# A change to a kernel

A Trainium2 kernel in Tile for eight cores. Each change is traced through the code before it is run; then its result is given, and at the end why.

## The inputs

From the reference program:

~~~python
D_MODEL = 1024
BATCH = 1
SEQ = 1024
DEPTH = 1
ATT_HEADS = 4
ATT_HEAD_DIM = 128
ATT_WIDTH = ATT_HEADS * ATT_HEAD_DIM
IDX_HEADS = 8
IDX_DIM = 64
TOPK_MAX = 256
Q_BLOCK = 128
GLA_HEADS = 4
GLA_DK = 64
GLA_DV = 128
GLA_WIDTH = GLA_HEADS * GLA_DV
GLA_GATE_RANK = 16
GLA_TAU = 16.0
GLA_CHUNK = 64
D_MIX = ATT_WIDTH + GLA_WIDTH
D_FF = ((8 * D_MODEL + 2) // 3 + 255) // 256 * 256
N_MOD = 6
NORM_EPS = 1e-6
IN_SPLITS = (ATT_WIDTH, ATT_WIDTH, ATT_WIDTH,
             IDX_HEADS * IDX_DIM, IDX_DIM, IDX_HEADS,
             GLA_HEADS * GLA_DK, GLA_HEADS * GLA_DK,
             GLA_WIDTH, GLA_WIDTH, GLA_GATE_RANK)
D_IN = sum(IN_SPLITS)
kernel_name = 'hymba_dsa_gla_adaln_block'
_drawn_inputs = setup_float32
def setup_float32(seed: int = 0) -> dict:
    key = jax.random.key(0)
    ks = jax.random.split(key, 16)
    def nrm(k, shape, scale):
        return jax.random.normal(k, shape, jnp.float32) * scale
    return {
        'x': nrm(ks[0], (BATCH, SEQ, D_MODEL), 1.0),
        'c': nrm(ks[1], (BATCH, D_MODEL), 1.0),
        'w_mod': nrm(ks[2], (DEPTH, D_MODEL, N_MOD * D_MODEL), D_MODEL ** -0.5),
        'b_mod': nrm(ks[3], (DEPTH, N_MOD * D_MODEL), 0.02),
        'norm1_g': 1.0 + nrm(ks[4], (DEPTH, D_MODEL), 0.02),
        'w_in': nrm(ks[5], (DEPTH, D_MODEL, D_IN), D_MODEL ** -0.5),
        'w_gate2': nrm(ks[6], (DEPTH, GLA_GATE_RANK, GLA_HEADS * GLA_DK), GLA_GATE_RANK ** -0.5),
        'b_gate2': nrm(ks[7], (DEPTH, GLA_HEADS * GLA_DK), 0.02),
        'att_out_g': 1.0 + nrm(ks[8], (DEPTH, ATT_WIDTH), 0.02),
        'gla_out_g': 1.0 + nrm(ks[9], (DEPTH, GLA_DV), 0.02),
        'w_out': nrm(ks[10], (DEPTH, D_MIX, D_MODEL), D_MIX ** -0.5),
        'norm2_g': 1.0 + nrm(ks[11], (DEPTH, D_MODEL), 0.02),
        'w_gate_up': nrm(ks[12], (DEPTH, D_MODEL, 2 * D_FF), D_MODEL ** -0.5),
        'w_down': nrm(ks[13], (DEPTH, D_FF, D_MODEL), D_FF ** -0.5),
        'final_g': 1.0 + nrm(ks[14], (D_MODEL,), 0.02),
    }
def setup_float32(seed=0):
    import zlib
    import numpy as np
    out = dict(_drawn_inputs(seed))
    spreads = {}
    factors = {'b_gate2': 8.0, 'att_out_g': 7.739, 'gla_out_g': 7.802, 'norm2_g': 4.763, 'final_g': 2.906}
    for name, (base, spread) in spreads.items():
        noise = np.random.default_rng([zlib.crc32(name.encode()), seed]).standard_normal(out[name].shape)
        drawn = base * np.exp(spread * noise) if base else spread * noise
        out[name] = jnp.asarray(drawn.astype(out[name].dtype))
    for name, factor in factors.items():
        out[name] = (out[name] * factor).astype(out[name].dtype)
    return out
def setup_inputs():
    return {k: jnp.asarray(v).astype(jnp.bfloat16) for k, v in setup_float32(0).items()}
~~~

## The kernel

This version passes the check below. Parts that the changes do not touch are left out, as marked.

~~~python
import numpy as np
import concourse.bass as bass
from concourse import mybir
BF = mybir.dt.bfloat16
F32 = mybir.dt.float32
F32R = mybir.dt.float32r
AF = mybir.ActivationFunctionType
OP = mybir.AluOpType
ET = mybir.EngineType
G = [list(range(8))]
EPS = 1e-6
NROUND = 5
# ... lines 13 to 32 left out
def _const_table():
# ... lines 34 to 38 left out
    low = (i[None, :] <= i[:, None]).astype(np.float32)
# ... lines 40 to 47 left out
    rnd = np.zeros((128, 3 * NROUND + 3 + 8), np.float32)
# ... lines 49 to 53 left out
def kernel(tc, ins, outs):
    nc = tc.nc
    out = outs[0]
    V, S, T, P, SY = nc.vector, nc.scalar, nc.tensor, nc.gpsimd, nc.sync
    ct_np = _const_table()
    CW = ct_np.shape[1]
    itab = nc.inline_tensor(np.eye(128, dtype=np.float32))
    ctab = nc.inline_tensor(ct_np)
    ptab = nc.inline_tensor(_core_table())
    with tc.manual_schedule(engines={ET.PE, ET.DVE, ET.Activation, ET.SP}), \
            tc.sbuf_pool(name="sb", bufs=1) as sb, tc.psum_pool(name="ps", bufs=1) as ps:
        def big():
            return ps.tile([128, 1024], F32, name="big", tag="big", bufs=2)
        def sm(shape=(128, 512), dt=F32):
            return ps.tile(list(shape), dt, name="sm", tag="sm", bufs=2)
        def jk():
            return sb.tile([128, 1024], BF, name="junk", tag="junk", bufs=2)
        def wait_for(dma, gate):
            tc.add_manual_dep(dma.ins, gate.ins.name, mybir.DependencyInfo(mybir.DependencyClass.Sync, mybir.DependencyReason.DATA), reason="queue order")
        def allgather(dst, src, stream, gate=False):
            with tc.collective(replica_groups=G, shared_outs=[dst], sems=1, stream=stream) as cc:
                (recv,) = cc.sems
                inc = cc.remote_dma_broadcast_einops(dst, src, remote_sem=recv, repeat="R p f -> S p R f")
                if gate:
                    gt_ = sb.tile([1, 1], F32, name="gate", tag="gate", bufs=2)
# ... lines 79 to 116 stand in the diff
                d = eng.dma_start(out=t[:, a:a + ks, :], in_=src[:, a:a + ks, :])
                if gate is not None and a == 0:
                    wait_for(d, gate)
            return t
        identb = sb.tile([128, 128], BF, name="identb")
        V.tensor_copy(identb[:], identf[:])
        onesb = sb.tile([128, 128], BF, name="onesb")
        P.memset(onesb[:], 1.0)
        qiz = sb.tile([128, 8, 128], F32R, name="qiz", tag="fA")
        V.memset(qiz[:].bitcast(F32), 0.0)
# ... lines 127 to 170 stand in the diff
            ph = sb.tile([128, nb], F32, name=name + "h")
            V.tensor_copy(ph[:], p[:, :, 0])
            o = sb.tile([128, nb], F32, name=name)
            V.tensor_tensor(o[:], ph[:], p[:, :, 1], op=OP.add)
            every = sb.tile([128, 8, nb], F32, name=name + "e")
# ... lines 176 to 192 stand in the diff
        SY.dma_start(out=bg2[:], in_=ins["b_gate2"][0:1, :])
# ... lines 194 to 207 stand in the diff
        A1 = sb.tile([128, 8], F32, name="A1")
        V.tensor_tensor(A1[:], m1f[:, 8:16], vt[:, 16:24], op=OP.add)
        V.scalar_tensor_tensor(A1[:], A1[:], 1.0, vt[:, 56:64], op0=OP.add, op1=OP.mult)
        V.tensor_tensor(sh1[:], m1f[:, 0:8], vt[:, 8:16], op=OP.add)
        hf = sb.tile([128, 8, 128], F32, name="hf", tag="fB")
# ... lines 213 to 257 stand in the diff
                wait_for(d, gate2)
        w_gv = wload(win[:, :, 2632:3144], 8, 512, 2)
        w_k = wload(win[:, :, 512:1024], 8, 512, 2)
        w_v = wload(win[:, :, 1024:1536], 8, 512, 2)
        w_q = wload(win[:, :, 0:512], 8, 512, 2)
        w_go = wload(win[:, :, 3144:3656], 8, 512, 2)
# ... lines 264 to 275 left out
        SY.dma_start(out=fg[:], in_=ins["final_g"][:].unsqueeze(0).to_broadcast([128, 1024]))
        wds = ins["w_down"][0].rearrange("(k p) n -> p k n", p=128)
        wd = [wload(wds[:, k:min(k + 4, 22), :], min(4, 22 - k), 1024, 1) for k in range(0, 22, 4)]
        def proj_t(w, n_):
            p = sm()
            for t in range(n_):
                for k in range(8):
                    T.matmul(p[:, t * 128:(t + 1) * 128], lhsT=w[:, k, t * 128:(t + 1) * 128], rhs=hh[:, k, :], start=(k == 0), stop=(k == 7))
            return p
        def proj(w, n_):
            p = sm((128, n_))
            for k in range(8):
                T.matmul(p[:], lhsT=hh[:, k, :], rhs=w[:, k, 0:n_], start=(k == 0), stop=(k == 7))
            return p
        def vt2():
            v2_p = sm((128, NV - 64), BF)
            T.transpose(v2_p[:], vecs[64:NV, :], identb[64:NV, 64:NV])
# ... lines 293 to 315 stand in the diff
            T.matmul(d_p[:], lhsT=dmat, rhs=az[:], start=False, stop=True)
            ex_p = sm((128, 2, 8))
# ... lines 318 to 333 stand in the diff
        kt = sb.tile([128, 2, 128], BF, name="kt")
        sx = sb.tile([128, 2, 128], F32, name="sx")
# ... lines 336 to 359 stand in the diff
                T.transpose(t_p[:, t * 128:(t + 1) * 128], qe[:, t * 128:(t + 1) * 128], identb[:])
                T.transpose(t_p[:, 256 + t * 128:256 + (t + 1) * 128], ke[:, t * 128:(t + 1) * 128], identb[:])
# ... lines 362 to 367 left out
        def gla_at():
            at_p = sm()
            for h in range(4):
                for c in range(2):
                    T.matmul(at_p[:, h * 128 + c * 64:h * 128 + c * 64 + 64], lhsT=kt[:, h // 2, :], rhs=qz[:, c, h, c * 64:(c + 1) * 64], start=True, stop=True)
# ... lines 373 to 400 stand in the diff
        def mod2_a():
            m2_.append(mod_gemv(wm2, 4, "m2")[0])
# ... lines 403 to 413 left out
        def mod2_c():
            for g, gr in enumerate((g1r, g2r)):
                g_p = big()
                for j in range(2):
# ... lines 418 to 442 stand in the diff
                T.matmul(oh, lhsT=at[:, h, :], rhs=gv[:, h * 128:(h + 1) * 128], start=True, stop=False)
                T.matmul(oh, lhsT=qz[:, 0, h, :], rhs=s0[:, h // 2, :], start=False, stop=False)
                T.matmul(oh, lhsT=qz[:, 1, h, :], rhs=s1[:, h // 2, :], start=False, stop=True)
# ... lines 446 to 455 stand in the diff
            gt_p = sm((128, 512), BF)
            for h in range(4):
                T.transpose(gt_p[:, h * 128:(h + 1) * 128], gl[:, h * 128:(h + 1) * 128], identb[:])
            glT = sb.tile([128, 512], BF, name="glT")
            S.activation(glT[:], gt_p[:], AF.Copy, scale=vt[:, 76:77])
            mx_p = big()
            for j in range(2):
                for k in range(4):
# ... lines 464 to 469 stand in the diff
        def accum(h):
# ... lines 471 to 493 stand in the diff
        ssq = sb.tile([128, 1], F32, name="ssq")
        S.activation(jk()[:], scz[:], AF.Square, accum_out=ssq[:])
        mean = sb.tile([128, 1], F32, name="mean")
# ... lines 497 to 513 stand in the diff
        V.tensor_scalar(zn[:], zf[:], nb[:], -1.0, op0=OP.subtract, op1=OP.mult)
        tau = sb.tile([128, 3], F32, name="tau", tag="tau", bufs=2)
# ... lines 516 to 524 stand in the diff
            for i in range(2):
                V.tensor_scalar(jz[:], zn[:], tau[:, i:i + 1], None, op0=OP.is_le, op1=OP.add, accum_out=cnt[:, i:i + 1])
# ... lines 527 to 536 stand in the diff
            V.scalar_tensor_tensor(Ln[:], mm[:], -d, L[:], op0=OP.mult, op1=OP.add)
# ... lines 538 to 556 stand in the diff
        thr = sb.tile([128, 1], F32, name="thr")
        V.scalar_tensor_tensor(j8[:], rnd[:, 3 * NROUND + 3:3 * NROUND + 11], ix[:], m8[:], op0=OP.is_equal, op1=OP.mult, accum_out=thr[:])
# ... lines 559 to 576 stand in the diff
                for j in range(4):
                    T.matmul(t_p[:, j * 128:(j + 1) * 128], lhsT=pes[h][:, (4 * q + j) * 128:(4 * q + j + 1) * 128], rhs=dgs[h][:], start=True, stop=True)
                if q:
# ... lines 580 to 591 stand in the diff
            V.tensor_scalar(nmx[:], mx[:], -SCL, None, op0=OP.mult)
# ... lines 593 to 621 stand in the diff
        for j in range(2):
            js = slice(j * 512, (j + 1) * 512)
            for k in range(4):
                T.matmul(ma_p[:, js], lhsT=oT[:, k, :], rhs=wo_a[:, k, js], start=(k == 0), stop=(k == 3))
            V.tensor_tensor(x1[:, js], ma_p[:, js], g1r[:, js], op=OP.mult)
            V.scalar_tensor_tensor(x1[:, js], x1[:, js], rho[:], base[:, js], op0=OP.mult, op1=OP.add)
# ... lines 628 to 635 stand in the diff
            qs = slice(q * 512, (q + 1) * 512)
            V.tensor_scalar(xn2[:, qs], x1[:, qs], r2[:], None, op0=OP.mult)
# ... lines 638 to 647 left out
        for f0 in range(0, 22, 4):
            nf = min(4, 22 - f0)
            g_p = big()
            for u_ in range(2):
                for f in range(nf):
                    for k in range(8):
                        T.matmul(g_p[:, u_ * 512 + f * 128:u_ * 512 + (f + 1) * 128], lhsT=wgu[f0 // 4][u_][:, k, f * 128:(f + 1) * 128], rhs=h2[:, k, :], start=(k == 0), stop=(k == 7))
# ... lines 655 to 660 stand in the diff
        def down(f, j):
            js = slice(j * 512, (j + 1) * 512)
# ... lines 663 to 666 left out
        for j in range(2):
# ... lines 668 to 670 left out
            V.tensor_tensor(x2[:, js], y_p[:, js], g2r[:, js], op=OP.mult)
            V.tensor_tensor(x2[:, js], x2[:, js], x1[:, js], op=OP.add)
# ... lines 673 to 680 stand in the diff
            js = slice(j * 512, (j + 1) * 512)
            V.scalar_tensor_tensor(yo[:, js], x2[:, js], r3[:], fg[:, js], op0=OP.mult, op1=OP.mult)
# ... lines 683 to 688 left out
~~~

## The check

Each version is built for the chip and then run in the instruction-level simulator with its race detector on. The run must end, and the outputs must be finite and agree with the reference within bounds. A version can fail by a data race, a semaphore race, a deadlock, NaN or inf, wrong values, a read of memory that it has not written, or a refusal by the build. The simulator fills memory that was never written with NaN and refuses most reads of bytes that still belong to an earlier tile. Tile gives a tile its slot at its first write; tiles of one tag take their slots in the order in which the code first writes them, while other ready work may be reordered; a deadlock over slots is found when the kernel is built.

## Change 1, to the kernel above

~~~diff
--- before.py
+++ after.py
@@ -79,38 +79,37 @@
                     g = tc.keep_in_program_order(P.memset(gt_[:], 0.0))
                 cc.wait_inc(recv, inc, acquire=[dst])
             return g if gate else None
-        def prow(v, n, name):
-            o = sb.tile([128, n], F32, name=name)
-            with tc.high_priority():
-                P.tensor_tensor(o[:], v, pw[:].to_broadcast([128, n]) if n > 1 else pw[:], op=OP.pow)
-            return o
-        pw = sb.tile([128, 1], F32, name="pw")
-        P.memset(pw[:], -0.5)
+        def rsq(o, v, scale=1.0, bias=None):
+            l = sb.tile([128, o.shape[-1]], F32, name="ln", tag=f"ln{o.shape[-1]}", bufs=2)
+            S.activation(l[:], v, AF.Ln, scale=scale, bias=0.0 if bias is None else bias)
+            S.activation(o, l[:], AF.Exp, scale=-0.5)
+        epsc = sb.tile([128, 1], F32, name="epsc")
+        P.memset(epsc[:], EPS)
+        c80 = sb.tile([128, 1], F32, name="c80")
+        P.memset(c80[:], 80.0)
         pid = nc.sync.partition_id()
         x = sb.tile([128, 1024], BF, name="x", tag="x")
         S.dma_start(out=x[:], in_=ins["x"][0])
         identf = sb.tile([128, 128], F32, name="identf")
         S.dma_start(out=identf[:], in_=itab[:, :])
         NV = 77
+        cv = sb.tile([8, 128], BF, name="cv")
+        S.dma_start(out=cv[:], in_=ins["c"][0].rearrange("(b p) -> b p", p=128))
+        S.preload_act_table_set("natural_log_exp_and_others")
         vecs = sb.tile([NV, 128], BF, name="vecs")
-        S.dma_start(out=vecs[0:8, :], in_=ins["c"][0].rearrange("(b p) -> b p", p=128))
+        P.memset(vecs[0:8, :], 0.0)
         S.dma_start(out=vecs[8:56, :], in_=ins["b_mod"][0].rearrange("(b p) -> b p", p=128))
         S.dma_start(out=vecs[56:64, :], in_=ins["norm1_g"][0].rearrange("(b p) -> b p", p=128))
         wm1 = sb.tile([128, 8, 256], BF, name="wm1", tag="w", bufs=NW)
         wmod = ins["w_mod"][0].rearrange("(k p) n -> p k n", p=128)
         for k in range(0, 8, 4):
             SY.dma_start(out=wm1[:, k:k + 4, :], in_=wmod[:, k:k + 4, bass.ds(pid * 256, 256)])
-        SY.dma_start(out=vecs[64:72, :], in_=ins["norm2_g"][0].rearrange("(b p) -> b p", p=128))
-        SY.dma_start(out=vecs[72:76, :], in_=ins["att_out_g"][0].rearrange("(b p) -> b p", p=128))
-        SY.dma_start(out=vecs[76:77, :], in_=ins["gla_out_g"][0:1, :])
         win = ins["w_in"][0].rearrange("(k p) n -> p k n", p=128)
         wi = sb.tile([128, 8, 584], BF, name="wi", tag="kTa")
-        for k in range(0, 4, 2):
+        for k in range(0, 8, 2):
             SY.dma_start(out=wi[:, k:k + 2, :], in_=win[:, k:k + 2, 1536:2120])
+        cst = sb.tile([128, CW], F32, name="cst")
         pt = sb.tile([128, 24], F32, name="pt")
-        SY.dma_start(out=pt[:], in_=ptab[bass.ds(pid * 128, 128), :])
-        cst = sb.tile([128, CW], F32, name="cst")
-        SY.dma_start(out=cst[:], in_=ctab[:, :])
         def wload(src, k, n, ks, eng=SY, gate=None):
             t = sb.tile([128, 4096], BF, name="wc", tag="w", bufs=NW)[:, 0:k * n].rearrange("p (k n) -> p k n", k=k)
             for a in range(0, k, ks):
@@ -127,44 +126,37 @@
         qz = sb.tile([128, 2, 4, 128], BF, name="qz")
         P.memset(qz[:], 0.0)
         st = sb.tile([128, 2, 128], F32, name="st")
-        P.memset(st[:], 0.0)
         tri = cst[:, 0:128]
         dmat = cst[:, 128:256]
         low = cst[:, 256:384]
         sel = cst[:, 384:392]
         rnd = cst[:, 392:392 + 3 * NROUND + 11]
         def warm(n):
-            p = sm()
+            p = big()
             for _ in range(n):
-                T.matmul(p[:], lhsT=identb[:], rhs=x[:, 0:512], start=True, stop=True)
-        vt_p = sm((128, NV), BF)
-        T.transpose(vt_p[:, 0:64], vecs[0:64, :], identb[0:64, 0:64])
-        warm(6)
+                T.matmul(p[:, 0:512], lhsT=identb[:], rhs=x[:, 0:512], start=True, stop=True)
+        c_p = sm((128, 8), BF)
+        T.transpose(c_p[:], cv[:], identb[0:8, 0:8])
+        warm(5)
+        cf = sb.tile([128, 8], F32, name="cf")
+        V.tensor_copy(cf[:], c_p[:])
         c_ = sb.tile([128, 8], F32, name="c_")
-        V.tensor_scalar(c_[:], vt_p[:, 0:8], -80.0, None, op0=OP.max)
-        vt = sb.tile([128, NV], F32, name="vt")
-        V.tensor_copy(vt[:, 0:64], vt_p[:, 0:64])
-        ss1 = sb.tile([128, 1], F32, name="ss1")
+        V.tensor_scalar(c_[:], cf[:], -80.0, None, op0=OP.max)
         ec = sb.tile([128, 8], F32, name="ec")
         S.activation(ec[:], c_[:], AF.Exp, scale=-1.0)
+        ss1 = sb.tile([128, 1], F32, name="ss1")
         S.activation(jk()[:], x[:], AF.Square, accum_out=ss1[:])
         V.tensor_scalar(ec[:], ec[:], 1.0, None, op0=OP.add)
         V.reciprocal(ec[:], ec[:])
         scf = sb.tile([128, 8], F32, name="scf")
-        V.tensor_tensor(scf[:], vt[:, 0:8], ec[:], op=OP.mult)
+        V.tensor_tensor(scf[:], cf[:], ec[:], op=OP.mult)
         chl = sb.tile([128, 8, 2], BF, name="chl")
         V.tensor_copy(chl[:, :, 0], scf[:])
         V.tensor_tensor(chl[:, :, 1], scf[:], chl[:, :, 0], op=OP.subtract)
-        v1 = sb.tile([128, 1], F32, name="v1")
-        V.tensor_scalar(v1[:], ss1[:], 1.0 / 1024, EPS, op0=OP.mult, op1=OP.add)
-        r1 = prow(v1[:], 1, "r1")
-        drf = sb.tile([128, 128], F32, name="drf")
-        V.tensor_scalar(drf[:], identf[:], r1[:], None, op0=OP.mult)
-        drh = sb.tile([128, 2, 128], BF, name="drh")
-        V.tensor_copy(drh[:, 0, :], drf[:])
-        V.tensor_tensor(drh[:, 1, :], drf[:], drh[:, 0, :], op=OP.subtract)
+        r1 = sb.tile([128, 1], F32, name="r1")
+        rsq(r1[:], ss1[:], 1.0 / 1024, epsc[:])
         def mod_gemv(wt, nb, name, gate=False):
-            p = sm((128, nb, 2))
+            p = ps.tile([128, nb, 2], F32, name="mp", tag="acc") if gate else sm((128, nb, 2))
             for b in range(nb):
                 for k in range(8):
                     T.matmul(p[:, b, :], lhsT=wt[:, k, b * 128:(b + 1) * 128], rhs=chl[:, k, :], start=(k == 0), stop=(k == 7))
@@ -176,17 +168,24 @@
             g = allgather(every[:], o[:], name, gate)
             return every, g
         m1, gate1 = mod_gemv(wm1, 2, "m1", True)
-        xt_p = big()
+        drf = sb.tile([128, 128], F32, name="drf")
+        V.tensor_scalar(drf[:], identf[:], r1[:], None, op0=OP.mult)
+        drh = sb.tile([128, 2, 128], BF, name="drh")
+        V.tensor_copy(drh[:, 0, :], drf[:])
+        V.tensor_tensor(drh[:, 1, :], drf[:], drh[:, 0, :], op=OP.subtract)
+        warm(3)
+        xt_p = [sm(), sm()]
         for k in range(8):
             for u in range(2):
-                T.matmul(xt_p[:, k * 128:(k + 1) * 128], lhsT=x[:, k * 128:(k + 1) * 128], rhs=drh[:, u, :], start=(u == 0), stop=(u == 1))
-        warm(3)
-        for k in range(4, 8, 2):
-            d = SY.dma_start(out=wi[:, k:k + 2, :], in_=win[:, k:k + 2, 1536:2120])
-            if k == 4:
-                wait_for(d, gate1)
+                T.matmul(xt_p[k // 4][:, (k % 4) * 128:(k % 4 + 1) * 128], lhsT=x[:, k * 128:(k + 1) * 128], rhs=drh[:, u, :], start=(u == 0), stop=(u == 1))
+        warm(4)
+        SY.dma_start(out=cst[:], in_=ctab[:, :])
+        d = SY.dma_start(out=pt[:], in_=ptab[bass.ds(pid * 128, 128), :])
+        SY.dma_start(out=vecs[64:72, :], in_=ins["norm2_g"][0].rearrange("(b p) -> b p", p=128))
+        SY.dma_start(out=vecs[72:76, :], in_=ins["att_out_g"][0].rearrange("(b p) -> b p", p=128))
+        SY.dma_start(out=vecs[76:77, :], in_=ins["gla_out_g"][0:1, :])
         wlr = sb.tile([128, 8, 16], BF, name="wlr")
-        SY.dma_start(out=wlr[:], in_=win[:, :, 3656:3672])
+        wait_for(SY.dma_start(out=wlr[:], in_=win[:, :, 3656:3672]), gate1)
         wg2 = sb.tile([16, 256], BF, name="wg2")
         SY.dma_start(out=wg2[:], in_=ins["w_gate2"][0])
         bg2 = sb.tile([1, 256], BF, name="bg2")
@@ -194,14 +193,12 @@
         w_gqk = sb.tile([128, 4096], BF, name="wc", tag="w", bufs=NW)[:].rearrange("p (k n) -> p k n", k=8)
         for k in range(0, 4, 2):
             SY.dma_start(out=w_gqk[:, k:k + 2, :], in_=win[:, k:k + 2, 2120:2632])
+        vt = sb.tile([128, NV], F32, name="vt")
+        vt_p = ps.tile([128, 64], BF, name="vtp", tag="acc")
+        T.transpose(vt_p[:], vecs[0:64, :], identb[0:64, 0:64])
+        V.tensor_copy(vt[:, 0:64], vt_p[:])
         wk2 = sb.tile([128, 8, 2, 64], BF, name="wk2", tag="pp", bufs=2)
         V.tensor_copy(wk2[:, 0:4], wi[:, 0:4, 512:576].unsqueeze(2).to_broadcast([128, 4, 2, 64]))
-        m01 = sb.tile([128, 8, 128], BF, name="m01", tag="pp", bufs=2)
-        for j in range(8):
-            V.tensor_scalar(m01[:, j, :], low, pt[:, 16 + j:17 + j], pt[:, 8 + j:9 + j], op0=OP.mult, op1=OP.add)
-        m01 = m01[:].rearrange("p a b -> p (a b)")
-        cmb = sb.tile([128, 1024], BF, name="cmb", tag="cmb")
-        V.tensor_scalar(cmb[:], m01, 1e30, -1e30, op0=OP.mult, op1=OP.add)
         V.tensor_copy(wk2[:, 4:8], wi[:, 4:8, 512:576].unsqueeze(2).to_broadcast([128, 4, 2, 64]))
         m1f = m1[:].rearrange("p r b -> p (r b)")
         sh1 = sb.tile([128, 8], F32, name="sh1")
@@ -213,45 +210,48 @@
         hh = sb.tile([128, 8, 128], BF, name="hh", tag="hh")
         hl = sb.tile([128, 8, 128], BF, name="hl", tag="hl")
         for k in range(4):
-            S.activation(hf[:, k, :], xt_p[:, k * 128:(k + 1) * 128], AF.Identity, scale=A1[:, k:k + 1], bias=sh1[:, k:k + 1])
+            S.activation(hf[:, k, :], xt_p[0][:, k * 128:(k + 1) * 128], AF.Identity, scale=A1[:, k:k + 1], bias=sh1[:, k:k + 1])
         for k in range(4, 8):
-            V.tensor_scalar(hf[:, k, :], xt_p[:, k * 128:(k + 1) * 128], A1[:, k:k + 1], sh1[:, k:k + 1], op0=OP.mult, op1=OP.add)
-        for q, e in ((1, V), (0, V)):
-            s = slice(4 * q, 4 * q + 4)
-            V.tensor_copy(hh[:, s, :], hf[:, s, :])
-            V.tensor_tensor(hl[:, s, :], hf[:, s, :], hh[:, s, :], op=OP.subtract)
-        KO = [4, 5, 6, 7, 0, 1, 2, 3]
-        ki_p = sm((128, 128))
-        n = 0
-        for k in KO:
-            for hx in (hh, hl):
-                T.matmul(ki_p[:], lhsT=wk2[:, k].rearrange("p a b -> p (a b)"), rhs=hx[:, k, :], start=(n == 0), stop=(n == 15))
-                n += 1
+            V.tensor_scalar(hf[:, k, :], xt_p[1][:, (k - 4) * 128:(k - 3) * 128], A1[:, k:k + 1], sh1[:, k:k + 1], op0=OP.mult, op1=OP.add)
+        S.copy(hh[:, 0:4, :], hf[:, 0:4, :])
+        V.tensor_copy(hh[:, 4:8, :], hf[:, 4:8, :])
+        for s_ in (slice(4, 8), slice(0, 4)):
+            V.tensor_tensor(hl[:, s_, :], hf[:, s_, :], hh[:, s_, :], op=OP.subtract)
+        KO = [(u, k) for k0 in (4, 0) for u in (0, 1) for k in range(k0, k0 + 4)]
+        HX = (hh, hl)
+        pa = big()
+        ki_p, wx_p, lr_p = pa[:, 0:128], pa[:, 512:520], pa[0:16, 640:768]
+        for n, (u, k) in enumerate(KO):
+            T.matmul(ki_p, lhsT=wk2[:, k].rearrange("p a b -> p (a b)"), rhs=HX[u][:, k, :], start=(n == 0), stop=(n == 15))
         ki = sb.tile([128, 128], F32R, name="ki")
-        V.tensor_copy(ki[:], ki_p[:])
+        V.tensor_copy(ki[:], ki_p)
         kia = sb.tile([128, 8, 128], F32R, name="kia", tag="kia")
         gate2 = allgather(kia[:], ki[:], "ki", True)
-        wx_p = sm((128, 8))
-        n = 0
-        for k in KO:
-            for hx in (hh, hl):
-                T.matmul(wx_p[:], lhsT=hx[:, k, :], rhs=wi[:, k, 576:584], start=(n == 0), stop=(n == 15))
-                n += 1
+        for n, (u, k) in enumerate(KO):
+            T.matmul(wx_p, lhsT=HX[u][:, k, :], rhs=wi[:, k, 576:584], start=(n == 0), stop=(n == 15))
         wx = sb.tile([128, 8], F32, name="wx")
-        V.tensor_copy(wx[:], wx_p[:])
-        qi_p = sm()
+        V.tensor_copy(wx[:], wx_p)
+        qi_p = [sm(), sm()]
         for t in range(4):
-            n = 0
-            for k in KO:
-                for hx in (hh, hl):
-                    T.matmul(qi_p[:, t * 128:(t + 1) * 128], lhsT=wi[:, k, t * 128:(t + 1) * 128], rhs=hx[:, k, :], start=(n == 0), stop=(n == 15))
-                    n += 1
+            for n, (u, k) in enumerate(KO):
+                T.matmul(qi_p[t // 2][:, (t % 2) * 128:(t % 2 + 1) * 128], lhsT=wi[:, k, t * 128:(t + 1) * 128], rhs=HX[u][:, k, :], start=(n == 0), stop=(n == 15))
         dw = sb.tile([128, 8, 128], F32R, name="dw", tag="fB")
         for h in range(8):
             V.tensor_scalar(dw[:, h, :], identf[:], wx[:, h:h + 1], None, op0=OP.mult)
-        for d in range(2):
-            b0 = slice(64 * d, 64 * d + 64)
-            V.tensor_copy(qiz[b0, d::2, :], qi_p[b0].rearrange("p (t i) -> p t i", t=4))
+        for t2 in range(2):
+            for d in range(2):
+                b0 = slice(64 * d, 64 * d + 64)
+                src = qi_p[t2][b0, 0:256].rearrange("p (t i) -> p t i", t=2)
+                if t2:
+                    V.tensor_copy(qiz[b0, 4 + d::2, :], src)
+                else:
+                    S.copy(qiz[b0, d:4:2, :], src)
+        m01 = sb.tile([128, 8, 128], BF, name="m01", tag="pp", bufs=2)
+        for j in range(8):
+            V.tensor_scalar(m01[:, j, :], low, pt[:, 16 + j:17 + j], pt[:, 8 + j:9 + j], op0=OP.mult, op1=OP.add)
+        m01 = m01[:].rearrange("p a b -> p (a b)")
+        cmb = sb.tile([128, 1024], BF, name="cmb", tag="cmb")
+        V.tensor_scalar(cmb[:], m01, 1e30, -1e30, op0=OP.mult, op1=OP.add)
         for k in range(4, 8, 2):
             d = SY.dma_start(out=w_gqk[:, k:k + 2, :], in_=win[:, k:k + 2, 2120:2632])
             if k == 4:
@@ -293,23 +293,29 @@
             S.copy(vt[:, 64:NV], v2_p[:])
         az = sb.tile([128, 256], F32, name="az")
         rz = sb.tile([128, 256], F32, name="rz")
+        glr = sb.tile([16, 128], BF, name="glr")
+        z_p = []
         def gate_a():
             p = sm((16, 128))
             for k in range(8):
                 T.matmul(p[:], lhsT=wlr[:, k, :], rhs=hh[:, k, :], start=(k == 0), stop=(k == 7))
-            glr = sb.tile([16, 128], BF, name="glr")
             S.copy(glr[:], p[:])
-            z_p = sm((128, 256))
-            T.matmul(z_p[:], lhsT=glr[:], rhs=wg2[:], start=True, stop=False)
-            T.matmul(z_p[:], lhsT=onesb[0:1, :], rhs=bg2[:], start=False, stop=True)
-            S.activation(az[:], z_p[:], AF.Abs)
-            S.activation(rz[:], z_p[:], AF.Relu, scale=-1.0)
+        def gate_a2():
+            z = sm((128, 256))
+            T.matmul(z[:], lhsT=glr[:], rhs=wg2[:], start=True, stop=False)
+            T.matmul(z[:], lhsT=onesb[0:1, :], rhs=bg2[:], start=False, stop=True)
+            z_p.append(z)
+        def gate_a3():
+            S.activation(az[:], z_p[0][:], AF.Abs)
+            S.activation(rz[:], z_p[0][:], AF.Relu, scale=-1.0)
+        def gate_a4():
             S.activation(az[:], az[:], AF.Exp, scale=-1.0)
             S.activation(az[:], az[:], AF.Ln, bias=1.0)
         ep = sb.tile([128, 256], F32, name="ep")
         en = sb.tile([128, 256], F32, name="en")
         ee = sb.tile([128, 2, 8], F32, name="ee")
         kvs = sb.tile([128, 130], F32, name="kvs")
+        gb = {}
         def gate_b():
             d_p = sm((128, 256))
             T.matmul(d_p[:], lhsT=dmat, rhs=rz[:], start=True, stop=False)
@@ -318,16 +324,42 @@
             for t in range(2):
                 T.matmul(ex_p[:, t, :], lhsT=rz[:, t * 128:(t + 1) * 128], rhs=sel, start=True, stop=False)
                 T.matmul(ex_p[:, t, :], lhsT=az[:, t * 128:(t + 1) * 128], rhs=sel, start=False, stop=True)
-            dd = sb.tile([128, 256], F32, name="dd")
-            V.tensor_scalar(dd[:], d_p[:], 960.0, -960.0, op0=OP.min, op1=OP.max)
+            gb["d"], gb["e"] = d_p, ex_p
+        dd = sb.tile([128, 256], F32, name="dd")
+        def gate_b1():
+            V.tensor_scalar(dd[:], gb["d"][:], 960.0, -960.0, op0=OP.min, op1=OP.max)
+        def gate_b2():
             S.activation(ep[:], dd[:], AF.Exp, scale=-1.0 / 16)
             S.activation(en[:], dd[:], AF.Exp, scale=1.0 / 16)
-            S.activation(ee[:, :, 0:6], ex_p[:, :, 0:6], AF.Exp, scale=-1.0 / 16)
-            S.activation(kvs[:, 128:130], ex_p[:, :, 6], AF.Copy, scale=-1.0 / 16)
+            S.activation(ee[:, :, 0:6], gb["e"][:, :, 0:6], AF.Exp, scale=-1.0 / 16)
+            S.activation(kvs[:, 128:130], gb["e"][:, :, 6], AF.Copy, scale=-1.0 / 16)
         qe = sb.tile([128, 256], BF, name="qe")
         ke = sb.tile([128, 256], BF, name="ke")
+        def proj_into(p, w):
+            for k in range(8):
+                T.matmul(p, lhsT=hh[:, k, :], rhs=w[:, k, :], start=(k == 0), stop=(k == 7))
+        def proj_t_into(p, w):
+            for t in range(4):
+                for k in range(8):
+                    T.matmul(p[:, t * 128:(t + 1) * 128], lhsT=w[:, k, t * 128:(t + 1) * 128], rhs=hh[:, k, :], start=(k == 0), stop=(k == 7))
+        pj = {}
+        def proj_a():
+            p = big()
+            pj["gqk"], pj["gv"] = p[:, 0:512], p[:, 512:1024]
+            proj_into(pj["gqk"], w_gqk)
+            proj_into(pj["gv"], w_gv)
+        def proj_b():
+            p = big()
+            pj["k"], pj["v"] = p[:, 0:512], p[:, 512:1024]
+            proj_t_into(pj["k"], w_k)
+            proj_into(pj["v"], w_v)
+        def proj_c():
+            p = big()
+            pj["q"], pj["go"] = p[:, 0:512], p[:, 512:1024]
+            proj_t_into(pj["q"], w_q)
+            proj_into(pj["go"], w_go)
         def gla_qk():
-            gq_p = proj(w_gqk, 512)
+            gq_p = pj["gqk"]
             V.scalar_tensor_tensor(qe[:], gq_p[:, 0:256], 0.125, ep[:], op0=OP.mult, op1=OP.mult)
             V.tensor_tensor(ke[:], gq_p[:, 256:512], en[:], op=OP.mult)
         gv = sb.tile([128, 512], BF, name="gv")
@@ -336,24 +368,25 @@
         tmpu = sb.tile([128, 2, 128], F32, name="tmpu")
         kva = sb.tile([128, 8, 130], F32, name="kva")
         def gla_v():
-            gv_p = proj(w_gv, 512)
-            S.copy(gv[:], gv_p[:])
-        def gla_state():
-            kvb = kvs[:, 0:128].bitcast(BF)
+            S.copy(gv[:], pj["gv"])
+        us = []
+        t3 = sb.tile([128, 2, 128], F32, name="t3")
+        def gla_u():
             for c in range(2):
-                u_p = sm((128, 2, 256))
-                for t in range(2):
-                    T.matmul(u_p[:, t, :], lhsT=ke[c * 64:(c + 1) * 64, t * 128:(t + 1) * 128], rhs=gv[c * 64:(c + 1) * 64, t * 256:(t + 1) * 256], start=True, stop=True)
+                u_p = sm((128, 2, 128))
                 for t in range(2):
                     for h2 in range(2):
-                        r = slice(h2 * 64, (h2 + 1) * 64)
-                        src = u_p[r, t, h2 * 128:(h2 + 1) * 128]
-                        if c == 0:
-                            S.activation(tmpu[r, t, :], src, AF.Copy, scale=ee[r, t, 4:5])
-                            S.activation(sx[r, t, :], src, AF.Copy, scale=ee[r, t, 5:6])
-                        else:
-                            V.scalar_tensor_tensor(kvb[r, t * 128:(t + 1) * 128], src, ee[r, t, 3:4], tmpu[r, t, :], op0=OP.mult, op1=OP.add)
+                        T.matmul(u_p[h2 * 64:(h2 + 1) * 64, t, :], lhsT=ke[c * 64:(c + 1) * 64, t * 128 + h2 * 64:t * 128 + (h2 + 1) * 64], rhs=gv[c * 64:(c + 1) * 64, t * 256 + h2 * 128:t * 256 + (h2 + 1) * 128], start=True, stop=True)
+                us.append(u_p)
+        def gla_s1():
+            for t in range(2):
+                S.activation(tmpu[:, t, :], us[0][:, t, :], AF.Copy, scale=ee[:, t, 4:5])
+                S.activation(t3[:, t, :], us[1][:, t, :], AF.Copy, scale=ee[:, t, 3:4])
+            P.tensor_tensor(kvs[:, 0:128].bitcast(BF).rearrange("p (t v) -> p t v", t=2), tmpu[:], t3[:], op=OP.add)
             allgather(kva[:], kvs[:], "kv")
+        def gla_s2():
+            for t in range(2):
+                S.activation(sx[:, t, :], us[0][:, t, :], AF.Copy, scale=ee[:, t, 5:6])
         def gla_tr():
             t_p = sm((128, 512), BF)
             for t in range(2):
@@ -373,28 +406,29 @@
             V.tensor_tensor(at[:], at_p[:].rearrange("p (h i) -> p h i", h=4), tri.unsqueeze(1).to_broadcast([128, 4, 128]), op=OP.mult)
         sg = sb.tile([128, 512], BF, name="sg")
         eg = sb.tile([128, 512], F32, name="eg")
-        c80 = sb.tile([128, 1], F32, name="c80")
-        P.memset(c80[:], 80.0)
-        def gla_go():
-            go_p = proj(w_go, 512)
-            S.activation(eg[:], go_p[:], AF.Relu, bias=c80[:])
+        def gla_go1():
+            S.activation(eg[:], pj["go"], AF.Relu, bias=c80[:])
+        def gla_go2():
             S.activation(eg[:], eg[:], AF.Exp, scale=-1.0, bias=c80[:])
+        def gla_go3():
             S.activation(eg[:], eg[:], AF.Ln, bias=1.0)
+        def gla_go4():
             S.activation(eg[:], eg[:], AF.Exp, scale=-1.0)
-            V.tensor_tensor(sg[:], go_p[:], eg[:], op=OP.mult)
+        def gla_go5():
+            V.tensor_tensor(sg[:], pj["go"], eg[:], op=OP.mult)
         kT = sb.tile([128, 512], BF, name="kT")
         kTa = sb.tile([128, 8, 512], BF, name="kTa", tag="kTa")
         vv = sb.tile([128, 512], BF, name="vv")
         va = sb.tile([128, 8, 512], BF, name="va", tag="va")
         qT = sb.tile([128, 512], BF, name="qT")
         def att_k():
-            S.copy(kT[:], proj_t(w_k, 4)[:])
+            S.copy(kT[:], pj["k"])
             allgather(kTa[:], kT[:], "k")
         def att_v():
-            S.copy(vv[:], proj(w_v, 512)[:])
+            S.copy(vv[:], pj["v"])
             allgather(va[:], vv[:], "v")
         def att_q():
-            S.copy(qT[:], proj_t(w_q, 4)[:])
+            S.copy(qT[:], pj["q"])
         md = sb.tile([128, 32], F32, name="md")
         A2 = sb.tile([128, 8], F32, name="A2")
         m2_ = []
@@ -418,25 +452,36 @@
                     T.matmul(g_p[:, j * 512:(j + 1) * 512], lhsT=onesb[:], rhs=dga_[0][:, g, 4 * j:4 * j + 4, :].rearrange("p a b -> p (a b)"), start=True, stop=True)
                 S.copy(gr[:], g_p[:])
         gae = sb.tile([128, 2, 8], F32, name="gae")
+        kml = []
         def gla_prefix():
             bsv = kva[:, :, 128:130]
-            ga = sb.tile([128, 2, 8], F32, name="ga")
+            ga = sb.tile([128, 2, 16], F32, name="ga")
+            gc = sb.tile([128, 2, 16], F32, name="gc")
+            P.memset(ga[:], 0.0)
+            P.memset(gc[:], 0.0)
             for t in range(2):
-                P.tensor_tensor(ga[:, t, :], bsv[:, :, t], pt[:, 8:16], op=OP.mult)
-            S.activation(gae[:], ga[:], AF.Exp)
+                P.tensor_tensor(ga[:, t, 0:8], bsv[:, :, t], pt[:, 8:16], op=OP.mult)
+            P.tensor_tensor(gc[:, :, 0:8], ga[:, :, 0:8], ga[:, :, 1:9], op=OP.add)
+            P.tensor_tensor(ga[:, :, 0:8], gc[:, :, 0:8], gc[:, :, 2:10], op=OP.add)
+            P.tensor_tensor(gc[:, :, 0:8], ga[:, :, 0:8], ga[:, :, 4:12], op=OP.add)
+            gx = sb.tile([128, 2, 8], F32, name="gx")
+            S.activation(gx[:], gc[:, :, 1:9], AF.Exp)
+            P.tensor_tensor(gae[:], gx[:], pt[:, 8:16].unsqueeze(1).to_broadcast([128, 2, 8]), op=OP.mult)
             for j in range(7):
-                km = sb.tile([128, 2, 128], F32, name="km", tag="km", bufs=2)
-                P.tensor_tensor(km[:], kva[:, j, 0:128].bitcast(BF).rearrange("p (t v) -> p t v", t=2), pt[:, 8 + j:9 + j].unsqueeze(2).to_broadcast([128, 2, 128]), op=OP.mult)
-                P.tensor_tensor(st[:], st[:], gae[:, :, j:j + 1].to_broadcast([128, 2, 128]), op=OP.mult)
-                P.tensor_tensor(st[:], st[:], km[:], op=OP.add)
+                km = sb.tile([128, 2, 128], F32, name="km", tag="km", bufs=2) if j else st
+                P.tensor_tensor(km[:], kva[:, j, 0:128].bitcast(BF).rearrange("p (t v) -> p t v", t=2), gae[:, :, j:j + 1].to_broadcast([128, 2, 128]), op=OP.mult)
+                if j:
+                    P.tensor_tensor(st[:], st[:], km[:], op=OP.add)
         base = sb.tile([128, 1024], F32, name="base", tag="base")
+        s0 = sb.tile([128, 2, 128], BF, name="s0")
+        s1 = sb.tile([128, 2, 128], BF, name="s1")
+        go_ = {}
+        grs = sb.tile([128, 4], F32, name="grs")
         def gla_out_a():
-            s0 = sb.tile([128, 2, 128], BF, name="s0")
-            s1 = sb.tile([128, 2, 128], BF, name="s1")
             for t in range(2):
-                V.tensor_scalar(s0[:, t, :], st[:, t, :], ee[:, t, 0:1], None, op0=OP.mult)
+                S.activation(s0[:, t, :], st[:, t, :], AF.Copy, scale=ee[:, t, 0:1])
                 V.scalar_tensor_tensor(sx[:, t, :], st[:, t, :], ee[:, t, 2:3], sx[:, t, :], op0=OP.mult, op1=OP.add)
-                V.tensor_scalar(s1[:, t, :], sx[:, t, :], ee[:, t, 1:2], None, op0=OP.mult)
+                S.activation(s1[:, t, :], sx[:, t, :], AF.Copy, scale=ee[:, t, 1:2])
             o_p = sm()
             for h in range(4):
                 oh = o_p[:, h * 128:(h + 1) * 128]
@@ -446,10 +491,10 @@
             gss = sb.tile([128, 4], F32, name="gss")
             for h in range(4):
                 S.activation(jk()[:, 0:128], o_p[:, h * 128:(h + 1) * 128], AF.Square, accum_out=gss[:, h:h + 1])
-            V.tensor_scalar(gss[:], gss[:], 1.0 / 128, EPS, op0=OP.mult, op1=OP.add)
-            grs = prow(gss[:], 4, "grs")
-            return o_p, grs
-        def gla_out_b(o_p, grs):
+            rsq(grs[:], gss[:], 1.0 / 128, epsc[:])
+            go_["o"] = o_p
+        def gla_out_b():
+            o_p = go_['o']
             gl = sb.tile([128, 512], BF, name="gl")
             for h in range(4):
                 V.scalar_tensor_tensor(gl[:, h * 128:(h + 1) * 128], o_p[:, h * 128:(h + 1) * 128], grs[:, h:h + 1], sg[:, h * 128:(h + 1) * 128], op0=OP.mult, op1=OP.mult)
@@ -464,6 +509,7 @@
                     T.matmul(mx_p[:, j * 512:(j + 1) * 512], lhsT=glT[:, k * 128:(k + 1) * 128], rhs=wo_g[:, k, j * 512:(j + 1) * 512], start=(k == 0), stop=(k == 3))
             V.tensor_tensor(base[:], mx_p[:], g1r[:], op=OP.mult)
             P.tensor_tensor(base[:], base[:], x[:], op=OP.add)
+        gate_a()
         acc = ps.tile([128, 1024], F32, name="acc", tag="acc")
         kif = kia[:].rearrange("p r f -> p (r f)")
         rls = []
@@ -471,23 +517,35 @@
             for j in range(2):
                 T.matmul(acc[:, j * 512:(j + 1) * 512], lhsT=dw[:, h, :], rhs=rls[h][:, j * 512:(j + 1) * 512], start=(h == 0), stop=(h == 7))
         for h in range(8):
-            s_p = big()
+            if h % 3 == 2:
+                sps = [sm(), sm()]
+                sps = [sps[0][:], sps[1][:]]
+            else:
+                s_p = big()
+                sps = [s_p[:, 0:512], s_p[:, 512:1024]]
             for j in range(2):
-                T.matmul(s_p[:, j * 512:(j + 1) * 512], lhsT=qiz[:, h, :], rhs=kif[:, j * 512:(j + 1) * 512], start=True, stop=True)
-            if h:
-                accum(h - 1)
-            rl = sb.tile([128, 1024], F32R, name="rl", tag="lm", bufs=2)
-            if h % 2:
-                V.tensor_scalar(rl[:], s_p[:], 0.0, None, op0=OP.max)
-            else:
-                S.activation(rl[:], s_p[:], AF.Relu)
+                T.matmul(sps[j], lhsT=qiz[:, h, :], rhs=kif[:, j * 512:(j + 1) * 512], start=True, stop=True)
+            if h == 1:
+                gate_a2()
+            if h > 1:
+                accum(h - 2)
+            rl = sb.tile([128, 1024], F32R, name="rl", tag="lm", bufs=3)
+            parts = [(rl[:, j * 512:(j + 1) * 512], sps[j]) for j in range(2)] if h % 3 == 2 else [(rl[:], s_p[:])]
+            for o_, i_ in parts:
+                if h % 2:
+                    V.tensor_scalar(o_, i_, 0.0, None, op0=OP.max)
+                else:
+                    S.activation(o_, i_, AF.Relu)
             rls.append(rl)
-            if h == 3:
-                vt2()
+            if h == 1:
+                gate_a3()
             if h == 4:
-                gate_a()
+                gate_a4()
+        accum(6)
         accum(7)
         gate_b()
+        proj_a()
+        proj_b()
         scz = sb.tile([128, 1024], F32, name="scz", tag="fA")
         ssum = sb.tile([128, 1], F32, name="ssum")
         V.scalar_tensor_tensor(scz[:], acc[:], 1.0, m01, op0=OP.mult, op1=OP.mult, accum_out=ssum[:])
@@ -497,17 +555,21 @@
         V.tensor_scalar(mean[:], ssum[:], pt[:, 1:2], None, op0=OP.mult)
         nm2 = sb.tile([128, 1], F32, name="nm2")
         V.scalar_tensor_tensor(nm2[:], mean[:], -1.0, mean[:], op0=OP.mult, op1=OP.mult)
-        gla_qk()
+        gate_b1()
         var = sb.tile([128, 1], F32, name="var")
         V.scalar_tensor_tensor(var[:], ssq[:], pt[:, 1:2], nm2[:], op0=OP.mult, op1=OP.add)
         V.tensor_scalar(var[:], var[:], 1e-20, None, op0=OP.max)
-        rs = prow(var[:], 1, "rs")
+        rs = sb.tile([128, 1], F32, name="rs")
+        rsq(rs[:], var[:])
+        gate_b2()
         gla_v()
-        gla_state()
         iw = sb.tile([128, 1], F32, name="iw")
         V.tensor_tensor(iw[:], rs[:], pt[:, 2:3], op=OP.mult)
         nb = sb.tile([128, 1], F32, name="nb")
         V.scalar_tensor_tensor(nb[:], mean[:], iw[:], pt[:, 3:4], op0=OP.mult, op1=OP.add)
+        dl = 4.0 ** -NROUND
+        nbh = sb.tile([128, 1], F32, name="nbh")
+        V.tensor_scalar(nbh[:], nb[:], dl + 0.001, None, op0=OP.add)
         zf = sb.tile([128, 1024], F32, name="zf", tag="kia")
         V.scalar_tensor_tensor(zf[:], scz[:], iw[:], cmb[:], op0=OP.mult, op1=OP.add)
         zn = sb.tile([128, 1024], BF, name="zn", tag="pp", bufs=2)
@@ -516,9 +578,11 @@
         V.tensor_scalar(tau[:], rnd[:, 0:3], 0.5, None, op0=OP.add)
         L = sb.tile([128, 1], F32, name="L", tag="L", bufs=2)
         V.memset(L[:], 0.5)
+        gla_qk()
+        gla_u()
         jz = sb.tile([128, 1024], BF, name="jz", tag="jz", bufs=2)
         jz2 = sb.tile([128, 1024], BF, name="jz2", tag="jz", bufs=2)
-        fill = {0: [gla_tr, att_k], 1: [gla_at, att_v], 2: [att_q, gla_prefix], 3: [gla_go], 4: [mod2_a]}
+        fill = {0: [gla_s1], 1: [att_k, att_v, proj_c], 2: [gla_s2, gla_tr, gla_at], 3: [att_q, gla_go1, gla_prefix], 4: [gla_go2, mod2_a]}
         for j in range(NROUND):
             cnt = sb.tile([128, 3], F32, name="cnt", tag="cnt", bufs=2)
             S.activation(jz2[:], zn[:], AF.Sign, scale=-1.0, bias=tau[:, 2:3], accum_out=cnt[:, 2:3])
@@ -527,10 +591,11 @@
             d = 4.0 ** -(j + 1)
             mm = sb.tile([128, 1], F32, name="mm", tag="mm", bufs=2)
             jm = sb.tile([128, 3], F32, name="jm", tag="jm", bufs=2)
-            V.scalar_tensor_tensor(jm[:], cnt[:], 1.0, rnd[:, 3 * NROUND:3 * NROUND + 3], op0=OP.mult, op1=OP.is_ge, accum_out=mm[:])
             if j + 1 < NROUND:
                 bs = sb.tile([128, 3], F32, name="bs", tag="bs", bufs=2)
                 V.tensor_scalar(bs[:], rnd[:, 3 * (j + 1):3 * (j + 2)], L[:], None, op0=OP.add)
+            V.scalar_tensor_tensor(jm[:], cnt[:], 1.0, rnd[:, 3 * NROUND:3 * NROUND + 3], op0=OP.mult, op1=OP.is_ge, accum_out=mm[:])
+            if j + 1 < NROUND:
                 tau = sb.tile([128, 3], F32, name="tau", tag="tau", bufs=2)
                 V.scalar_tensor_tensor(tau[:], mm[:].to_broadcast([128, 3]), -d, bs[:], op0=OP.mult, op1=OP.add)
             Ln = sb.tile([128, 1], F32, name="L", tag="L", bufs=2)
@@ -538,19 +603,19 @@
             L = Ln
             for f in fill[j]:
                 f()
-        dl = 4.0 ** -NROUND
-        nbh = sb.tile([128, 1], F32, name="nbh")
-        V.tensor_scalar(nbh[:], nb[:], dl + 0.001, None, op0=OP.add)
         hi = sb.tile([128, 1], F32, name="hi")
         V.tensor_tensor(hi[:], nbh[:], L[:], op=OP.subtract)
         gt = sb.tile([128, 1024], BF, name="gt", tag="junk", bufs=2)
+        V.tensor_scalar(gt[:], zf[:], hi[:], None, op0=OP.is_gt)
         cg = sb.tile([128, 1], F32, name="cg")
-        V.tensor_scalar(gt[:], zf[:], hi[:], None, op0=OP.is_gt, op1=OP.add, accum_out=cg[:])
+        S.activation(jk()[:], gt[:], AF.Copy, accum_out=cg[:])
         ym = sb.tile([128, 1024], F32, name="ym", tag="fA")
         V.scalar_tensor_tensor(ym[:], gt[:], -1e35, zf[:], op0=OP.mult, op1=OP.add)
+        ix = sb.tile([128, 1], F32, name="ix")
         m8 = sb.tile([128, 8], F32, name="m8")
         V.max(m8[:], ym[:])
-        ix = sb.tile([128, 1], F32, name="ix")
+        gla_go3()
+        gla_go4()
         V.tensor_scalar(ix[:], cg[:], -1.0, 255.0, op0=OP.mult, op1=OP.add)
         V.tensor_scalar(ix[:], ix[:], 0.0, 7.0, op0=OP.max, op1=OP.min)
         j8 = sb.tile([128, 8], F32, name="j8")
@@ -559,18 +624,18 @@
         V.tensor_scalar(thr[:], thr[:], pt[:, 4:5], -1e29, op0=OP.min, op1=OP.max)
         mb = sb.tile([128, 1024], BF, name="mb", tag="cmb")
         V.tensor_scalar(mb[:], zf[:], thr[:], -1e30, op0=OP.is_lt, op1=OP.mult)
+        gla_go5()
         SCL = 128.0 ** -0.5
         oT_p = ps.tile([128, 512], F32, name="oT_p", tag="acc")
         lps = {}
-        fill = {0: [], 1: [], 2: [], 3: []}
+        pes, dgs = {}, {}
         def logits(h):
             l_p = big()
             for j in range(2):
                 T.matmul(l_p[:, j * 512:(j + 1) * 512], lhsT=qT[:, h * 128:(h + 1) * 128], rhs=kTa[:, 4 * j:4 * j + 4, h * 128:(h + 1) * 128], start=True, stop=True)
             lps[h] = l_p
-        logits(0)
-        pes, dgs = {}, {}
-        def finish(h):
+        pTs = {}
+        def trans(h):
             pT = sb.tile([128, 1024], BF, name="pT", tag="pp", bufs=2)
             for q in range(2):
                 t_p = sm()
@@ -580,12 +645,21 @@
                     V.tensor_copy(pT[:, q * 512:(q + 1) * 512], t_p[:])
                 else:
                     S.copy(pT[:, q * 512:(q + 1) * 512], t_p[:])
+            pTs[h] = pT
+        def pv(h):
             for j in range(8):
-                T.matmul(oT_p[:, h * 128:(h + 1) * 128], lhsT=va[:, j, h * 128:(h + 1) * 128], rhs=pT[:, j * 128:(j + 1) * 128], start=(j == 0), stop=(j == 7))
+                T.matmul(oT_p[:, h * 128:(h + 1) * 128], lhsT=va[:, j, h * 128:(h + 1) * 128], rhs=pTs[h][:, j * 128:(j + 1) * 128], start=(j == 0), stop=(j == 7))
+        oT = sb.tile([128, 4, 128], BF, name="oT")
+        osq = sb.tile([128, 512], BF, name="osq")
+        def out_h(h):
+            hs = slice(h * 128, (h + 1) * 128)
+            S.activation(osq[:, hs], oT_p[:, hs], AF.Square)
+            S.activation(oT[:, h, :], oT_p[:, hs], AF.Copy, scale=vt[:, 72 + h:73 + h])
+        logits(0)
         for h in range(4):
             if h < 3:
                 logits(h + 1)
-            lm = sb.tile([128, 1024], F32, name="lm", tag="lm", bufs=2)
+            lm = sb.tile([128, 1024], F32, name="lm", tag="lm", bufs=3)
             mx = sb.tile([128, 1], F32, name="mx", tag="mx", bufs=2)
             V.tensor_tensor_reduce(lm[:], lps[h][:], mb[:], 1.0, -3e38, op0=OP.add, op1=OP.max, accum_out=mx[:])
             nmx = sb.tile([128, 1], F32, name="nmx", tag="nmx", bufs=2)
@@ -593,29 +667,30 @@
             pe = sb.tile([128, 1024], BF, name="pe", tag="jz", bufs=2)
             lsum = sb.tile([128, 1], F32, name="lsum", tag="lsum", bufs=2)
             S.activation(pe[:], lm[:], AF.Exp, scale=SCL, bias=nmx[:], accum_out=lsum[:])
+            if h:
+                trans(h - 1)
+                pv(h - 1)
             if h == 0:
                 mod2_b()
-            if h:
-                finish(h - 1)
             V.reciprocal(lsum[:], lsum[:])
             dg2 = sb.tile([128, 128], BF, name="dg2", tag="dg2", bufs=2)
             V.tensor_scalar(dg2[:], identf[:], lsum[:], None, op0=OP.mult)
             pes[h], dgs[h] = pe, dg2
-        o_p, grs = gla_out_a()
-        finish(3)
-        osq = sb.tile([128, 512], BF, name="osq")
-        S.activation(osq[:], oT_p[:], AF.Square)
-        oT = sb.tile([128, 4, 128], BF, name="oT")
-        for h in range(4):
-            V.tensor_scalar(oT[:, h, :], oT_p[:, h * 128:(h + 1) * 128], vt[:, 72 + h:73 + h], None, op0=OP.mult)
-        mod2_c()
-        gla_out_b(o_p, grs)
+            if h == 1:
+                gla_out_a()
+            if h == 2:
+                mod2_c()
+                gla_out_b()
+        trans(3)
+        for h in range(3):
+            out_h(h)
+        pv(3)
+        out_h(3)
         as_p = sm((128, 1))
         for h in range(4):
             T.matmul(as_p[:], lhsT=osq[:, h * 128:(h + 1) * 128], rhs=onesb[:, 0:1], start=(h == 0), stop=(h == 3))
-        rv = sb.tile([128, 1], F32, name="rv")
-        V.tensor_scalar(rv[:], as_p[:], 1.0 / 512, EPS, op0=OP.mult, op1=OP.add)
-        rho = prow(rv[:], 1, "rho")
+        rho = sb.tile([128, 1], F32, name="rho")
+        rsq(rho[:], as_p[:], 1.0 / 512, epsc[:])
         ma_p = big()
         x1 = sb.tile([128, 1024], F32, name="x1", tag="fB")
         xs = sb.tile([128, 2], F32, name="xs")
@@ -628,8 +703,9 @@
             S.activation(jk()[:, 0:512], x1[:, js], AF.Square, accum_out=xs[:, j:j + 1])
         v2 = sb.tile([128, 1], F32, name="v2")
         V.tensor_tensor(v2[:], xs[:, 0:1], xs[:, 1:2], op=OP.add)
-        V.tensor_scalar(v2[:], v2[:], 1.0 / 1024, EPS, op0=OP.mult, op1=OP.add)
-        r2 = prow(v2[:], 1, "r2")
+        r2 = sb.tile([128, 1], F32, name="r2")
+        rsq(r2[:], v2[:], 1.0 / 1024, epsc[:])
+        S.preload_act_table_set("silu_and_others")
         xn2 = sb.tile([128, 1024], BF, name="xn2", tag="hl")
         h2 = sb.tile([128, 8, 128], BF, name="h2", tag="hh")
         for q in range(2):
@@ -655,6 +731,7 @@
             sl = sb.tile([128, 512], BF, name="sl", tag="sl", bufs=2)
             S.activation(sl[:, 0:nf * 128], g_p[:, 0:nf * 128], AF.Silu)
             V.tensor_tensor(actT[:, f0:f0 + nf, :].rearrange("p a b -> p (a b)"), g_p[:, 512:512 + nf * 128], sl[:, 0:nf * 128], op=OP.mult)
+        S.preload_act_table_set("natural_log_exp_and_others")
         y_p = ps.tile([128, 1024], F32, name="y_p", tag="acc")
         x2 = sb.tile([128, 1024], F32, name="x2", tag="base")
         fs = sb.tile([128, 2], F32, name="fs")
@@ -673,8 +750,8 @@
             S.activation(jk()[:, 0:512], x2[:, js], AF.Square, accum_out=fs[:, j:j + 1])
         v3 = sb.tile([128, 1], F32, name="v3")
         V.tensor_tensor(v3[:], fs[:, 0:1], fs[:, 1:2], op=OP.add)
-        V.tensor_scalar(v3[:], v3[:], 1.0 / 1024, EPS, op0=OP.mult, op1=OP.add)
-        r3 = prow(v3[:], 1, "r3")
+        r3 = sb.tile([128, 1], F32, name="r3")
+        rsq(r3[:], v3[:], 1.0 / 1024, epsc[:])
         yo = sb.tile([128, 1024], BF, name="yo", tag="cmb")
         o3 = out[0].rearrange("(r p) f -> p r f", p=128)
         for j in range(2):
~~~

### Trace

1. The hunks in order.
   - `prow`/`pw` become `rsq` (Ln then Exp, tags `ln1`/`ln4`). New `epsc`, `cv`; `vecs[0:8]` is memset; `c80` and DMAs move.
   - `warm` uses `big`; `c` goes through `c_p`. The gated `mod_gemv` uses tag `acc`. `xt_p` becomes two `sm` tiles. `vt_p` moves to `acc` and fills `vt[:, 0:64]`.
   - `KO` is reordered; `pa` holds `ki_p` and `wx_p`; `qi_p` is two `sm` tiles; `m01`/`cmb` move later.
   - The gate is split in parts; `proj_a/b/c` write `big`; `gla_state` becomes `gla_u/s1/s2`; `gla_go` splits in five; `gla_prefix` uses suffix sums.
   - The index loop borrows `sm` at h = 2, 5; `lm` gets 3 slots; the call of `vt2()` at h == 3 disappears.
   - The search, attention, output part and norms are reordered, with activation table preloads.

2. Does PSUM still fit? `big` is 2 x 4096 bytes, `sm` 2 x 2048, `acc` 4096: 16384 bytes per partition, all of the 16 KiB.

3. Early part: who writes `cf`? `c_p` is [128, 8] from `cv` [8, 128] with an 8 x 8 identity; `V.tensor_copy(cf[:], c_p[:])` precedes `c_` and `scf`. `vecs[0:8, :]` is memset, so the 64-row transpose reads written rows. Vector columns 8:64 still reach `vt`. `ss1` is written by the Square before `rsq(r1[:], ss1[:], ...)`. This closes.

4. Tag `acc` in write order: `mp`, `vtp`, `acc`, `oT_p`, `y_p`. `mp` is finished by the adds of `ph` and `o`; `vtp` by the copy to `vt[:, 0:64]`; `acc` by `scz`; `oT_p` by `out_h(3)`, before `y_p`. No holder waits on its successor.

5. Do the groups in `pa` clear one another? `ki_p` is columns 0:128, bank 0; `wx_p` is 512:520, bank 1. `lr_p` is never used. The Trainium skill's page on PSUM says a first matmul clears the bits of its own 2 KiB bank only, so the ki group is safe. KO has 16 entries, n = 0 starts, n = 15 stops.

6. Index loop slots. h = 0 and 1 take `big`; h = 1 also writes `z` in `sm`, and `gate_a3` reads it at the end of h = 1. h = 2 needs both `sm` slots, after `z` has its last reader. h = 5 likewise, h = 7 takes `big`. At h, `accum(h - 2)` runs before the new `rl`: at h = 3 slot 0 is retaken after `accum(0)` was issued at h = 2; at h = 7 the slot of 4 is retaken after `accum(4)` at h = 6. `accum(6)`, `accum(7)` end it.

7. After the loop. `gate_b` holds both `sm` slots; `gate_b1` and `gate_b2` free them before `gla_u` writes two. `gla_s1` frees `us[1]`, `gla_s2` frees `us[0]` before `gla_tr`. `proj_a` and `proj_b` hold both `big` slots; `gla_v` and `gla_qk` free the first before `proj_c`; `att_k`, `att_v` free the second for `logits(0)`; `gla_go5` and `att_q` free `proj_c`'s for `logits(1)`.

8. `gla_u` writes partitions `h2 * 64` with M = 64 from rows `c * 64`. Each c has its own tile and therefore bank, so the two row tiles never share a bank; the scales then cover all 128 partitions. The GpSimd add in `gla_s1` reads SBUF only.

9. `gla_prefix`: `ga` and `gc` are 16 wide and zeroed; slices 1:9, 2:10, 4:12 stay inside, and columns 8 up stay zero. After three doublings column j holds the sum over j..7, and `gc[:, :, 1:9]` gives the decay after j. `st` is written whole at j = 0, so the lost memset is covered.

10. Attention: at h = 2, `logits(3)` holds a `big` slot until the reduce at h = 3, while `mod2_c` and `gla_out_b` need three `big` tiles inside h = 2. Does that lock? `lps[2]` is read by the reduce before them, so one slot is free; the first `g_p` ends with `S.copy(gr[:], g_p[:])`, the second reuses it, then `mx_p`. With slots taken from a free pool, one slot carries all three; a strict rotation would instead put the second `g_p` behind a later reduce, which sits behind `base` on the Vector engine. Slots come from the free pool, so no cycle follows. `o_p` likewise leaves one `sm` slot for `trans(1)`.

11. Now the moved readers of `vt`. `S.activation(oT[:, h, :], ..., scale=vt[:, 72 + h:73 + h])` reads columns 72:76, and `S.activation(glT[:], gt_p[:], AF.Copy, scale=vt[:, 76:77])` reads column 76. Who writes them? `V.tensor_copy(vt[:, 0:64], vt_p[:])` stops at 64. The remaining writer is inside `vt2`: `S.copy(vt[:, 64:NV], v2_p[:])`.

12. Who calls `vt2`? The old loop had `if h == 3:` / `vt2()`, and the hunk replaces those lines by `if h == 1:` / `gate_a3()`. The two `fill` entries for calls name `gla_s1, att_k, att_v, proj_c, gla_s2, gla_tr, gla_at, att_q, gla_go1, gla_prefix, gla_go2, mod2_a`; the search's open calls are the gate, gla and proj functions; the attention loop calls `mod2_b`, `gla_out_a`, `mod2_c`, `gla_out_b`. No added line calls `vt2`. The body of `mod2_b` is left out, but it is unchanged, and the old code needed the call at h == 3.

13. Follow it: `vt` is untagged with its own slot, so columns 64:77 were never written. `vecs[64:77]` is loaded by three DMAs and then transposed by nobody. In `gla_out_b` at h = 2 the scale is therefore unwritten memory, filled with NaN; `out_h(0)` follows with column 72. No schedule changes that.

14. Weighing. The slot question of step 10 is the only possible build cycle and closes with a free pool. The read of `vt[:, 64:77]` is certain on every schedule, and comes as a read of never-written bytes before any NaN could reach the output. The forecast is a failure on that read.

Verdict before the run: it reads memory that it has not written, or goes out of bounds (chance of passing: 6 in 100).

### Result

The version read memory that it had not written, or went out of bounds.

~~~text
concourse.bass_interp.WorkerFailure: Worker process crashed during simulation: 3 (exit code 1), 4 (exit code 1), 5 (exit code 1), 7 (exit code 1), 8 (exit code 1)
Worker 3 raised RuntimeError: Attempt to read data for sbuf tensor vt_244 (id: 40) accessed memory that's uninitialized
(The other workers' errors are in this exception's `raised`, and on stderr.)
~~~

## Trying a fix

Steps 11 to 13 found it: the message's uninitialized `vt_244` is `vt`, whose columns 64:77 lost their writer when the call of `vt2()` went. Worker 3 is one core. A repair has to call it again before `mod2_b()`, likely the first reader.

~~~diff
--- before.py
+++ after.py
@@ -540,4 +540,6 @@
             if h == 1:
                 gate_a3()
+            if h == 3:
+                vt2()
             if h == 4:
                 gate_a4()
~~~

The call at h == 3 writes `vt[:, 64:77]` before every later reader. It adds one `sm` tile: the two of h = 2 are freed by that step's Relus, and the copy frees it before h = 5 wants both. PSUM stays at 16384 bytes. The build already passed without the added tile, and with the slots freed in that order the tile should bring no cycle. What remains is a race or wrong value in the rewritten attention or scan that the first fault hid. Chance of passing: 83 in 100.

The patched version passed the check.

The pass confirms that the lost call was the fault: `vt2()` fills `vt[:, 64:77]` again, and no second fault was behind it. It does not show which reader came first, and the patched version was not run on a chip. The patch cures the fault and gives up no part of the change; it only borrows one `sm` slot between h = 2 and h = 5. A call in round 2 of the search's `fill` would also come before `mod2_b()`.

## Why change 1 failed

The rule that decides the case comes from the check: most reads of memory that the version has not written fail it, the read of `vt` here among them. `V.tensor_copy(vt[:, 0:64], vt_p[:])` does not reach the higher columns, and loading `vecs[64:77]` by DMA puts nothing into `vt`. In the starting kernel the call at h == 3 protected the readers. A chip would be harmed too: the code shows that `att_out_g` and `gla_out_g` would never reach the scales, which would hold whatever lay there (not run).

The trace in hindsight. The forecast was right, by the true cause; step 12 decided it, finding that no added line calls `vt2`. One slip there: "The two `fill` entries for calls" miscounts, since the changed code keeps one `fill` dictionary with five keys and twelve calls, and the other, `{0: [], 1: [], 2: [], 3: []}`, was removed. Step 12 also leans on the left-out `mod2_b`. Step 4 calls both readers of `mp` adds, but `V.tensor_copy(ph[:], p[:, :, 0])` is a copy and only the line for `o` adds; its conclusion stands. Step 13 names only printed readers, and `mod2_b`, run at h == 0, may read `vt` earlier. The patched version's pass settles the slot doubts of steps 4, 6, 7 and 10 in the build and simulator.

To carry over. When a change re-splits a loop's interleaved helper calls, list each helper that is still defined, check that something still calls it, and for each that lost its call name who else writes the bytes later code reads.
